# Two modulated transformer layers with convolution, window attention, pooling, feed-forward

A Trainium2 kernel in Tile, and a series of changes to it. Each change is traced through the code, then its result is given.

Each of the two layers normalises the 640 tokens in two halves, modulates them with columns of `mod[l]`, and forms three branches: a gated short convolution, window and context attention, and pooling. `branch` gates and projects each one and adds it into `merged`; `project` applies `w_out` and the residual, and `feed_forward` follows in two parts of 11 blocks. Matmul weights arrive by DMA into `raw`, are split into F32R `hi` and `lo`, and `gemm` accumulates three products per block in PSUM, while ScalarE and VectorE evacuate, normalise and convolve, and GpSimd zeroes padding and subtracts the attention bias from the mask. Activations share the tagged slots of pool `act` (h, mx, qk, vm, yc, tmp and others), and a tile takes its slot at its first write. The framework orders all reads and writes of a tile and gives a slot to the next tile only after the last access of the earlier one.

## The inputs

The reference program's inputs, by name, type and shape:

~~~text
x_prompt: float32 [1, 128, 1024]
x_sample: float32 [1, 512, 1024]
cache_kv: float32 [1, 2, 2, 8, 128, 64]
c: float32 [1, 1024]
c_ctx: float32 [1024]
w_mod: float32 [2, 1024, 6144]
b_mod: float32 [2, 6144]
g_norm1: float32 [2, 1024]
g_norm2: float32 [2, 1024]
w_in: float32 [2, 1024, 6656]
conv_w: float32 [2, 3, 512]
rpb: float32 [2, 8, 15, 31]
pool_w: float32 [2, 4, 128, 128]
pool_scale: float32 [2, 512]
w_branch: float32 [2, 3, 512, 1024]
w_out: float32 [2, 1024, 1024]
ffn_w_up: float32 [2, 1024, 5632]
ffn_conv: float32 [2, 3, 2816]
ffn_w_down: float32 [2, 2816, 1024]
g_final: float32 [1024]
~~~

## The kernel

This version passes the check below.

~~~python
from contextlib import ExitStack
import numpy as np
import concourse.bacc as bacc
import concourse.bass as bass
import concourse.tile as tile
from concourse import mybir
from concourse._compat import with_exitstack
from concourse.bass_utils import run_bass_kernel_spmd
F32 = mybir.dt.float32
F32R = mybir.dt.float32r
AF = mybir.ActivationFunctionType
ALU = mybir.AluOpType
P = 128
D = 1024
KD = D // P
L = 2
NLAT = 512
NCTX = 128
N = NLAT + NCTX
HALF = 320
HL = 256
HC = 64
DFF = 2816
KF = DFF // P
EPS = 1e-6
BIG = 1e30
BAND = (0, 8, 24, 32)
VAR = (0, 1, 1, 2)
NTMP = 8
NRAW = 3
NW = 2
NLEAD = 2
FTAGS = [("qk", 10)] * 10 + [("vm", 9)] * 9 + [("yc", 8)] * 3
VECN = {"b_mod": 48, "g1": 8, "g2": 8, "conv_w": 12, "ffn_conv": 66, "pool_scale": 4, "g_final": 8}
VEC = {}
NVEC = 0
for _name, _n in VECN.items():
    VEC[_name] = NVEC
    NVEC += _n * (1 if _name == "g_final" else 2)
PARTS = ((0, 11), (11, 22))
KSPLIT = (6, 5)
PADW = 644
LAT0, CTX0 = 1, 515
PPW = 672
PLAT0, PCTX0 = 8, 536
def halves(ap, n):
    return ap.rearrange("p (c n) -> p c n", c=2)
@with_exitstack
def hybrid_kernel(ctx: ExitStack, tc: tile.TileContext, a):
    nc = tc.nc
    const = ctx.enter_context(tc.tile_pool(name="const", bufs=1))
    wp = ctx.enter_context(tc.tile_pool(name="wp", bufs=1))
    act = ctx.enter_context(tc.tile_pool(name="act", bufs=1))
    sm = ctx.enter_context(tc.tile_pool(name="sm", bufs=3))
    psm = ctx.enter_context(tc.tile_pool(name="psm", bufs=3, space=bass.MemoryType.PSUM))
    pss = ctx.enter_context(tc.tile_pool(name="pss", bufs=2, space=bass.MemoryType.PSUM))
    dram = ctx.enter_context(tc.tile_pool(name="dram", bufs=1, space=bass.MemoryType.DRAM))
    ident = const.tile([P, P], F32, name="ident")
    nc.scalar.dma_start(ident, a["ident"])
    mask = const.tile([P, 3, 256], F32, name="mask")
    nc.scalar.dma_start(mask, a["mask"])
    ones = const.tile([P, 1], F32, name="ones")
    nc.vector.memset(ones, 1.0)
    bms = []
    for i in range(2):
        t = const.tile([P, 3, 384], F32, name=f"bm{i}")
        nc.gpsimd.memset(t[:, :, 256:384], 0.0)
        bms.append(t)
    vecs = const.tile([P, NVEC], F32, name="vecs")
    for name, n in VECN.items():
        for l in range(1 if name == "g_final" else L):
            o = VEC[name] + l * n
            nc.scalar.dma_start(vecs[:, o:o + n], a[name] if name == "g_final" else a[name][l])
    def vec(name, l, i, n=1):
        o = VEC[name] + l * VECN[name] + i
        return vecs[:, o:o + n]
    mod = [const.tile([P, 48, 2], F32, name=f"mod{l}") for l in range(L)]
    scale1 = [const.tile([P, 2, 8, 2], F32, name=f"scale1_{l}") for l in range(L)]
    xs = dram.tile([P, KD, N], F32, name="xs")
    count = [0]
    def uid(s):
        count[0] += 1
        return f"{s}_{count[0]}"
    def big(tag, bufs, dt=F32):
        return act.tile([P, N], dt, tag=tag, bufs=bufs, name=uid(tag))
    def tmp(dt=F32, width=N):
        t = act.tile([P, PPW], dt, tag="tmp", bufs=NTMP, name=uid("tmp"))
        return t[:, :width]
    def mmps():
        return psm.tile([P, 2, 512], F32, tag="mm", name=uid("mm"))
    def smps():
        return pss.tile([P, 512], F32, tag="ps", name=uid("ps"))
    def block(src, n=1024):
        raw = wp.tile([P, 1024], F32, tag="raw", bufs=NRAW, name=uid("raw"))
        nc.sync.dma_start(raw[:, :n], src)
        hi = wp.tile([P, 1024], F32R, tag="hi", bufs=NW, name=uid("hi"))
        lo = wp.tile([P, 1024], F32R, tag="lo", bufs=NW, name=uid("lo"))
        nc.scalar.copy(hi[:, :n], raw[:, :n])
        nc.vector.tensor_tensor(lo[:, :n], raw[:, :n], hi[:, :n].bitcast(F32), ALU.subtract)
        return hi, lo
    def cols(blk, k, w=P):
        return blk[0][:, k * w:(k + 1) * w], blk[1][:, k * w:(k + 1) * w]
    def gemm(ps, wts, xt, chunks=(0, 1)):
        n = len(wts)
        for k in range(n):
            (wh, wl), (xh, xl) = wts[k], xt[k]
            for c in chunks:
                nc.tensor.matmul(ps[:, c, :HALF], lhsT=wh, rhs=xh[:, c * HALF:(c + 1) * HALF],
                                 start=(k == 0), stop=False)
            for c in chunks:
                nc.tensor.matmul(ps[:, c, :HALF], lhsT=wh, rhs=xl[:, c * HALF:(c + 1) * HALF],
                                 start=False, stop=False)
            for c in chunks:
                nc.tensor.matmul(ps[:, c, :HALF], lhsT=wl, rhs=xh[:, c * HALF:(c + 1) * HALF],
                                 start=False, stop=(k == n - 1))
    def split(src, hi, lo):
        nc.scalar.copy(hi, src)
        nc.vector.tensor_tensor(lo, src, hi.bitcast(F32), ALU.subtract)
    def load_cond():
        out = []
        for name in ("c", "c_ctx"):
            ts = []
            for i in range(2):
                t = big("yc", 8)
                nc.sync.dma_start(t[:, :512], a[name][:, i * 512:(i + 1) * 512].to_broadcast([P, 512]))
                nc.scalar.activation(t[:, :512], t[:, :512], AF.Silu)
                ts.append(t)
            out.append(ts)
        return out
    def mod_block(l, i, cond):
        raw = wp.tile([P, 1024], F32, tag="raw", bufs=NRAW, name=uid("raw"))
        nc.sync.dma_start(raw, a["w_mod"][l, i])
        acc = sm.tile([P, 2, 2], F32, tag="macc", name=uid("macc"))
        scr = tmp(width=512)
        for s in range(2):
            for hf in range(2):
                nc.vector.scalar_tensor_tensor(
                    scr, raw[:, hf * 512:(hf + 1) * 512], 1.0, cond[s][hf][:, :512],
                    ALU.mult, ALU.mult, accum_out=acc[:, s, hf:hf + 1])
        nc.vector.scalar_tensor_tensor(
            mod[l][:, i, :], acc[:, :, 0], vec("b_mod", l, i), acc[:, :, 1], ALU.add, ALU.add)
    def mod_scale(l, which, k):
        i = (1, 4)[which] * 8 + k
        nc.vector.tensor_scalar(scale1[l][:, which, k, :], mod[l][:, i, :], 1.0,
                                vec(("g1", "g2")[which], l, k), ALU.add, ALU.mult)
    def rstd(x, c):
        sl = slice(c * HALF, (c + 1) * HALF)
        acc = None
        for k in range(KD):
            sq = act.tile([P, 384], F32, tag="s", bufs=4, name=uid("sq"))[:, :HALF]
            nc.scalar.activation(sq, x[k][:, sl], AF.Square)
            if acc is None:
                acc = sq
            else:
                nc.vector.tensor_tensor(acc, acc, sq, ALU.add)
        st = smps()
        blks = (0, 128, 192)
        for b, o in enumerate(blks):
            nc.tensor.matmul(st[:, b:b + 1], lhsT=acc[:, o:o + P], rhs=ones, start=True, stop=True)
        v = sm.tile([P, 3], F32, tag="rv", name=uid("rv"))
        r = sm.tile([P, 3], F32, tag="rr", name=uid("rr"))
        t = sm.tile([P, 3], F32, tag="rt", name=uid("rt"))
        nc.vector.tensor_scalar(v, st[:, :3], 1.0 / D, EPS, ALU.mult, ALU.add)
        nc.scalar.activation(t, v, AF.Sqrt)
        nc.vector.reciprocal(r, t)
        nc.vector.tensor_tensor(t, v, r, ALU.mult)
        nc.vector.tensor_tensor(t, t, r, ALU.mult)
        nc.vector.tensor_scalar(t, t, -0.5, 1.5, ALU.mult, ALU.add)
        nc.vector.tensor_tensor(r, r, t, ALU.mult)
        rb = smps()
        for b, (o, w) in enumerate(((0, 128), (128, 128), (256, 64))):
            nc.tensor.matmul(rb[:, o:o + w], lhsT=r[:, b:b + 1].to_broadcast([P, P]),
                             rhs=ident[:, P - w:], start=True, stop=True)
        return rb
    def norm_half(x, c, l, which, h, before=None):
        rb = rstd(x, c)
        for k in range(KD):
            if before is not None:
                before(k)
            t = act.tile([P, 384], F32, tag="s", bufs=4, name=uid("xr"))[:, :HALF]
            nc.vector.tensor_tensor(t, rb[:, :HALF], x[k][:, c * HALF:(c + 1) * HALF], ALU.mult)
            sh = mod[l][:, (0, 3)[which] * 8 + k, :]
            sc = scale1[l][:, which, k, :]
            for s, (o, w) in enumerate(((0, HL), (HL, HC))):
                if s == 1 or k % 2:
                    nc.vector.tensor_scalar(t[:, o:o + w], t[:, o:o + w], sc[:, s:s + 1], sh[:, s:s + 1],
                                            ALU.mult, ALU.add)
                else:
                    nc.scalar.activation(t[:, o:o + w], t[:, o:o + w], AF.Identity,
                                         bias=sh[:, s:s + 1], scale=sc[:, s:s + 1])
            hh, hl = h[k]
            split(t, hh[:, c * HALF:(c + 1) * HALF], hl[:, c * HALF:(c + 1) * HALF])
    def pair_tiles(n, tag, bufs):
        return [(big(tag, bufs, F32R), big(tag, bufs, F32R)) for _ in range(n)]
    def lat(t):
        return t.rearrange("p (c n) -> p c n", c=2)[:, :, 0:HL]
    def ctxv(t):
        return t.rearrange("p (c n) -> p c n", c=2)[:, :, HL:HALF]
    def h2(t, w):
        return t.rearrange("p (c n) -> p c n", c=2)
    def proj_in(l, i, h):
        blk = block(a["w_in"][l, i])
        ps = mmps()
        gemm(ps, [cols(blk, k) for k in range(KD)], h)
        return ps
    def leading(n, src, h, order=(0, 1)):
        blks = [block(src(i)) for i in range(n)]
        pss_ = [mmps() for _ in range(n)]
        for c in order:
            for b, p in zip(blks, pss_):
                gemm(p, [cols(b, k) for k in range(KD)], h, chunks=(c,))
        return pss_
    def padded():
        t = tmp(width=PADW)
        nc.gpsimd.memset(t[:, 0:1], 0.0)
        nc.gpsimd.memset(t[:, 513:515], 0.0)
        nc.gpsimd.memset(t[:, 643:644], 0.0)
        return t
    def pad_views(t):
        return (h2(t[:, LAT0:LAT0 + NLAT], HL), h2(t[:, CTX0:CTX0 + NCTX], HC))
    def dwconv(t, name, l, i, n):
        acc = tmp(width=PADW)
        w = [vec(name, l, j * n + i) for j in range(3)]
        inner = slice(1, PADW - 1)
        nc.scalar.activation(acc[:, inner], t[:, inner], AF.Copy, scale=w[1])
        nc.vector.scalar_tensor_tensor(acc[:, inner], t[:, 0:PADW - 2], w[0], acc[:, inner], ALU.mult, ALU.add)
        nc.vector.scalar_tensor_tensor(acc[:, inner], t[:, 2:PADW], w[2], acc[:, inner], ALU.mult, ALU.add)
        return acc
    def load_x(src):
        out = []
        for k in range(KD):
            t = big("mx", 8)
            nc.sync.dma_start(t, src[:, k, :])
            out.append(t)
        return out
    def qkv(l, h, more):
        qs, ks = [], []
        def evac_q(ps):
            q = big("qk", 10)
            blocked = q[:, 0:NLAT].rearrange("p (j r i) -> p r j i", j=4, i=16)
            for c in range(2):
                nc.scalar.activation(blocked[:, 4 * c:4 * c + 4],
                                     ps[:, c, 0:HL].rearrange("p (r j i) -> p r j i", j=4, i=16), AF.Copy, scale=-0.125)
            nc.scalar.activation(h2(q[:, NLAT:], HC), ps[:, :, HL:HALF], AF.Copy, scale=-0.125)
            qs.append(q)
        def evac_k(ps):
            t = len(ks)
            kt = big("qk", 10)
            nc.scalar.copy(h2(kt[:, :NLAT], HL), ps[:, :, 0:HL])
            nc.scalar.copy(h2(kt[:, NLAT:], HC), ps[:, :, HL:HALF])
            nc.sync.dma_start(a["o_k"][l, t * P:(t + 1) * P, :], kt[:, NLAT:])
            ks.append(kt)
        for p in leading(NLEAD, lambda i: a["w_in"][l, 12 + i], h):
            evac_q(p)
            more()
        for t in range(NLEAD, 4):
            evac_q(proj_in(l, 12 + t, h))
            more()
        for t in range(4):
            evac_k(proj_in(l, 16 + t, h))
            more()
        vps = [mmps() for _ in range(3)]
        for b in range(4):
            blk = block(a["w_v"][l, b])
            for i in range(5):
                o = vps[i // 2][:, i % 2, :]
                tok = slice(i * P, (i + 1) * P)
                for kk in range(2):
                    k = 2 * b + kk
                    wh, wl = cols(blk, kk, 512)
                    xh, xl = h[k]
                    nc.tensor.matmul(o, lhsT=xh[:, tok], rhs=wh, start=(k == 0), stop=False)
                    nc.tensor.matmul(o, lhsT=xh[:, tok], rhs=wl, start=False, stop=False)
                    nc.tensor.matmul(o, lhsT=xl[:, tok], rhs=wh, start=False, stop=(k == KD - 1))
        vn = []
        for i in range(5):
            t = big("mx", 8)
            (nc.scalar.copy if i % 2 else nc.vector.tensor_copy)(t[:, :512], vps[i // 2][:, i % 2, :])
            vn.append(t)
        vb = [[big("vm", 9) for _ in range(2)] for _ in range(4)]
        vc = big("vm", 9)
        nc.sync.dma_start(vc[0:64, :512], vn[2][0:64, :512])
        nc.sync.dma_start(vc[64:128, :512], vn[4][64:128, :512])
        place = ((0, 0), (0, 64), (1, 0), (1, 64), (2, 64), (3, 0), (3, 64), (4, 0))
        for j in range(4):
            for r in range(8):
                ti, po = place[r]
                po += BAND[j]
                nc.sync.dma_start(vb[j][r // 4][(r % 4) * 32:(r % 4) * 32 + 32, :512], vn[ti][po:po + 32, :512])
        nc.sync.dma_start(a["o_v"][l], vc[:, :512])
        return qs, ks, vb, vc
    def softmax(s_ps, w, bias):
        s = act.tile([P, 384], F32, tag="s", bufs=4, name=uid("s"))
        m = sm.tile([P, 1], F32, tag="m", name=uid("m"))
        z = sm.tile([P, 1], F32, tag="z", name=uid("z"))
        if bias is not None:
            nc.vector.tensor_tensor_reduce(s[:, :w], s_ps[:, :w], bias, 1.0, 3e38, ALU.add, ALU.min, accum_out=m)
            src = s[:, :w]
        else:
            nc.vector.tensor_reduce(m, s_ps[:, :w], axis=mybir.AxisListType.X, op=ALU.min)
            src = s_ps[:, :w]
        nc.scalar.activation(s[:, :w], src, AF.Exp, bias=m, scale=-1.0, accum_out=z)
        nc.vector.reciprocal(z, z)
        nc.vector.tensor_scalar(s[:, :w], s[:, :w], z, None, ALU.mult)
        return s
    def attention(l, qs, ks, vb, vc):
        kc = act.tile([P, 4, P], F32, tag="kc", bufs=1, name=uid("kc"))
        nc.sync.dma_start(kc, a["kc"][l])
        vca = act.tile([P, 512], F32, tag="vca", bufs=1, name=uid("vca"))
        nc.sync.dma_start(vca, a["vc"][l])
        ya = []
        for t in range(4):
            yt = tmp()
            for e in range(2):
                bm = bms[e]
                nc.sync.dma_start(bm[:, :, 0:256], a["bias"][l, 2 * t + e])
                nc.gpsimd.tensor_tensor(bm[:, :, 0:256], mask, bm[:, :, 0:256], ALU.subtract)
            for j in range(4):
                pt = act.tile([P, 3, 2, P], F32, tag="pt", bufs=2, name=uid("pt"))
                for e in range(2):
                    hs = slice(e * 64, e * 64 + 64)
                    sp = smps()
                    q = qs[t][hs, j * P:(j + 1) * P]
                    kb = ks[t][hs, 0:NLAT].rearrange("p (r w) -> p r w", w=64)[:, :, BAND[j]:BAND[j] + 32]
                    nc.tensor.matmul(sp[:, 0:256].rearrange("p (r c) -> p r c", c=32), lhsT=q, rhs=kb,
                                     start=True, stop=True)
                    nc.tensor.matmul(sp[:, 256:384], lhsT=q, rhs=kc[hs, t, :], start=True, stop=True)
                    s = softmax(sp, 384, bms[e][:, VAR[j], :])
                    tp = smps()
                    for b in range(3):
                        nc.tensor.transpose(tp[:, b * P:(b + 1) * P], s[:, b * P:(b + 1) * P], ident)
                    nc.scalar.copy(pt[:, :, e, :], tp[:, :384].rearrange("p (b q) -> p b q", b=3))
                y = smps()
                for b in range(3):
                    v = vb[j][b] if b < 2 else vca
                    nc.tensor.matmul(y[:, 0:256], lhsT=v[:, t * P:(t + 1) * P],
                                     rhs=pt[:, b].rearrange("p e q -> p (e q)"), start=(b == 0), stop=(b == 2))
                for e in range(2):
                    hs = slice(e * 64, e * 64 + 64)
                    nc.vector.tensor_copy(
                        yt[hs].rearrange("p (c n) -> p c n", c=2)[:, :, 0:HL]
                        .rearrange("p c (r w) -> p c r w", w=64)[:, :, :, 16 * j:16 * j + 16],
                        y[hs, e * P:(e + 1) * P].rearrange("p (c r i) -> p c r i", c=2, i=16))
            pt = act.tile([P, 3, 2, P], F32, tag="pt", bufs=2, name=uid("pt"))
            for e in range(2):
                hs = slice(e * 64, e * 64 + 64)
                sp = smps()
                nc.tensor.matmul(sp[:, 0:P], lhsT=qs[t][hs, NLAT:N], rhs=ks[t][hs, NLAT:N], start=True, stop=True)
                s = softmax(sp, P, None)
                tp = smps()
                nc.tensor.transpose(tp[:, 0:P], s[:, 0:P], ident)
                nc.scalar.copy(pt[:, 0, e, :], tp[:, 0:P])
            y = smps()
            nc.tensor.matmul(y[:, 0:256], lhsT=vc[:, t * P:(t + 1) * P],
                             rhs=pt[:, 0].rearrange("p e q -> p (e q)"), start=True, stop=True)
            for e in range(2):
                hs = slice(e * 64, e * 64 + 64)
                nc.vector.tensor_copy(ctxv(yt[hs]), h2(y[hs, e * P:(e + 1) * P], HC))
            yh, yl = big("qk", 10, F32R), big("qk", 10, F32R)
            split(yt, yh, yl)
            ya.append((yh, yl))
        return ya
    def short_conv(l, h):
        out = []
        for t in range(4):
            ps = proj_in(l, 4 + t, h)
            cg = tmp()
            nc.scalar.copy(h2(cg, HALF), ps[:, :, :HALF])
            ps = proj_in(l, 8 + t, h)
            pr = padded()
            for dst, src, g in zip(pad_views(pr), (ps[:, :, 0:HL], ps[:, :, HL:HALF]), (lat(cg), ctxv(cg))):
                nc.vector.tensor_tensor(dst, src, g, ALU.mult)
            cv = dwconv(pr, "conv_w", l, t, 4)
            ps = proj_in(l, t, h)
            y = tmp()
            for dst, src, g in zip((lat(y), ctxv(y)), (ps[:, :, 0:HL], ps[:, :, HL:HALF]), pad_views(cv)):
                nc.vector.tensor_tensor(dst, src, g, ALU.mult)
            yh, yl = big("yc", 8, F32R), big("yc", 8, F32R)
            split(y, yh, yl)
            out.append((yh, yl))
        return out
    def pooling(l, h):
        out = []
        pw = block(a["pool_w"][l], 512)
        for g in range(4):
            ps = proj_in(l, 24 + g, h)
            pz = tmp(width=PPW)
            nc.gpsimd.memset(pz[:, 0:PLAT0], 0.0)
            nc.gpsimd.memset(pz[:, PLAT0 + NLAT:PCTX0], 0.0)
            nc.gpsimd.memset(pz[:, PCTX0 + NCTX:PPW], 0.0)
            nc.scalar.copy(h2(pz[:, PLAT0:PLAT0 + NLAT], HL), ps[:, :, 0:HL])
            nc.scalar.copy(h2(pz[:, PCTX0:PCTX0 + NCTX], HC), ps[:, :, HL:HALF])
            s, y = tmp(width=PPW), tmp(width=PPW)
            src, step, width = pz, 1, PPW
            for _ in range(g + 1):
                width -= step
                nc.vector.tensor_tensor(s[:, :width], src[:, :width], src[:, step:step + width], ALU.add)
                src, step, s, y = s, step * 2, y, s
            s, y = y, s[:, :N]
            cn = tmp()
            nc.sync.dma_start(cn, a["inv_cnt"][g])
            half = step // 2
            for v, o, n in ((lat, PLAT0, NLAT), (ctxv, PCTX0, NCTX)):
                nc.vector.tensor_tensor(v(y), h2(s[:, o - half:o - half + n], n // 2), v(cn), ALU.mult)
                nc.vector.tensor_tensor(v(y), v(y), h2(pz[:, o:o + n], n // 2), ALU.subtract)
            dh, dl = tmp(F32R), tmp(F32R)
            split(y, dh, dl)
            ps = mmps()
            gemm(ps, [cols(pw, g)], [(dh, dl)])
            nc.scalar.activation(h2(y, HALF), ps[:, :, :HALF], AF.Copy, scale=vec("pool_scale", l, g))
            yh, yl = big("yc", 8, F32R), big("yc", 8, F32R)
            split(y, yh, yl)
            out.append((yh, yl))
        return out
    def branch(l, b, h, ys, merged, last=False):
        parts = []
        for mp in range(4):
            blk = block(a["w_branch"][l, b, mp])
            for mi in range(2):
                m = 2 * mp + mi
                ps = proj_in(l, 28 + 8 * b + m, h)
                g = tmp()
                nc.scalar.activation(h2(g, HALF), ps[:, :, :HALF], AF.Sigmoid)
                ps = mmps()
                gemm(ps, [cols(blk, mi * 4 + k) for k in range(4)], ys)
                if b == 0:
                    merged.append(big("mx", 8))
                    nc.vector.tensor_tensor(h2(merged[m], HALF), ps[:, :, :HALF], h2(g, HALF), ALU.mult)
                else:
                    nc.vector.tensor_tensor(h2(g, HALF), ps[:, :, :HALF], h2(g, HALF), ALU.mult)
                    nc.vector.tensor_tensor(merged[m], merged[m], g, ALU.add)
                if last:
                    hi, lo = big("yc", 8, F32R), big("vm", 9, F32R)
                    split(merged[m], hi, lo)
                    parts.append((hi, lo))
        return parts
    def residual(l, x, ps, m, part, chunks=(0, 1)):
        gt = mod[l][:, part * 8 + m, :]
        lo, hi = chunks[0], chunks[-1] + 1
        xv = h2(x[m], HALF)[:, lo:hi]
        for s, sl in enumerate((slice(0, HL), slice(HL, HALF))):
            nc.vector.scalar_tensor_tensor(xv[:, :, sl], ps[:, lo:hi, sl], gt[:, s:s + 1], xv[:, :, sl],
                                           ALU.mult, ALU.add)
    def project(l, x, get, part, xt, n_last):
        for m in range(KD - n_last):
            ps = mmps()
            gemm(ps, get(m), xt)
            residual(l, x, ps, m, part)
        if n_last:
            ms = range(KD - n_last, KD)
            blks = {m: get(m) for m in ms}
            pp = {m: mmps() for m in ms}
            for c in range(2):
                for m in ms:
                    gemm(pp[m], blks[m], xt, chunks=(c,))
                    residual(l, x, pp[m], m, part, chunks=(c,))
    def feed_forward(l, x, h, todo):
        lead = leading(NLEAD, lambda i: a["w_up"][l, i], h)
        cond = load_cond()
        for f0, f1 in PARTS:
            gs = []
            for f in range(f0, f1):
                if f < NLEAD:
                    ps = lead[f]
                else:
                    blk = block(a["w_up"][l, f])
                    ps = mmps()
                    gemm(ps, [cols(blk, k) for k in range(KD)], h)
                u = padded()
                for dst, src in zip(pad_views(u), (ps[:, :, 0:HL], ps[:, :, HL:HALF])):
                    nc.scalar.copy(dst, src)
                cv = dwconv(u, "ffn_conv", l, f, KF)
                nc.scalar.activation(cv[:, 1:PADW - 1], cv[:, 1:PADW - 1], AF.Gelu_apprx_tanh)
                blk = block(a["w_up"][l, KF + f])
                ps = mmps()
                gemm(ps, [cols(blk, k) for k in range(KD)], h)
                y = tmp()
                for dst, src, g in zip((lat(y), ctxv(y)), (ps[:, :, 0:HL], ps[:, :, HL:HALF]), pad_views(cv)):
                    nc.vector.tensor_tensor(dst, src, g, ALU.mult)
                i = 2 * (f - f0)
                gh, gl = big(*FTAGS[i], F32R), big(*FTAGS[i + 1], F32R)
                split(y, gh, gl)
                gs.append((gh, gl))
                for _ in range(3):
                    if todo:
                        todo.pop(0)(cond)
            def wdown(m):
                out = []
                k0 = f0
                for n in KSPLIT:
                    blk = block(a["w_down"][l, m, :, k0 * P:(k0 + n) * P], n * P)
                    out += [cols(blk, k) for k in range(n)]
                    k0 += n
                return out
            project(l, x, wdown, 5, gs, 1 if f1 == KF else 0)
    def mods(l, idx):
        def do(i):
            def go(cond):
                mod_block(l, i, cond)
                if i // 8 in (1, 4):
                    mod_scale(l, i // 32, i % 8)
            return go
        return [do(i) for i in idx]
    def layer(l, x):
        h = pair_tiles(KD, "h", 16)
        todo = []
        cond = None
        if l == 0:
            cond = load_cond()
            start = mods(0, [8 * p + k for k in range(KD) for p in (1, 0)])
            def before(k):
                for f in start[2 * k:2 * k + 2]:
                    f(cond)
            norm_half(x, 0, l, 0, h, before)
            todo = mods(0, range(16, 40))
        else:
            norm_half(x, 0, l, 0, h)
        norm_half(x, 1, l, 0, h)
        if l:
            for k in range(KD):
                nc.sync.dma_start(xs[:, k, :], x[k])
        def more():
            for _ in range(3):
                if todo:
                    todo.pop(0)(cond)
        qs, ks, vb, vc = qkv(l, h, more)
        assert not todo
        ya = attention(l, qs, ks, vb, vc)
        merged = []
        branch(l, 0, h, short_conv(l, h), merged)
        branch(l, 2, h, pooling(l, h), merged)
        mh = branch(l, 1, h, ya, merged, last=True)
        x = load_x(xs if l else a["x"])
        def wout(m):
            blk = block(a["w_out"][l, m])
            return [cols(blk, k) for k in range(KD)]
        project(l, x, wout, 2, mh, NLEAD)
        h = pair_tiles(KD, "h", 16)
        for c in range(2):
            norm_half(x, c, l, 1, h)
        todo = mods(l, range(40, 48)) if l == 0 else []
        if l + 1 < L:
            todo += mods(l + 1, range(48))
        feed_forward(l, x, h, todo)
        assert not todo
        return x
    x = load_x(a["x"])
    for l in range(L):
        x = layer(l, x)
    for c in range(2):
        rb = rstd(x, c)
        for k in range(KD):
            t = act.tile([P, 384], F32, tag="s", bufs=4, name=uid("y"))[:, :HALF]
            nc.vector.scalar_tensor_tensor(t, x[k][:, c * HALF:(c + 1) * HALF], vec("g_final", 0, k), rb[:, :HALF],
                                           ALU.mult, ALU.mult)
            nc.sync.dma_start(a["o_y"][:, k, c * HALF:(c + 1) * HALF], t)
def _blocks(w, n):
    lead, (k, m) = w.shape[:-2], w.shape[-2:]
    w = w.reshape(lead + (k // P, P, m // n, n))
    i = len(lead)
    w = w.transpose(tuple(range(i)) + (i + 2, i + 1, i, i + 3))
    return w.reshape(lead + (m // n, P, k // P * n))
def _vector(v):
    return v.reshape(v.shape[0], -1, P).transpose(0, 2, 1)
def _taps(w):
    return w.reshape(L, 3, -1, P).transpose(0, 3, 1, 2).reshape(L, P, -1)
def _tokens(lat, ctx):
    both = np.concatenate([lat.reshape(2, HL, D), ctx.reshape(2, HC, D)], axis=1).reshape(N, D)
    return both.T.reshape(KD, P, N).transpose(1, 0, 2)
def _window_index():
    j = np.array([0, 1, 3])
    cs = np.clip(j * 16 - 8, 0, 32)
    qc = j[:, None] * 16 + np.arange(16)
    kc = cs[:, None] + np.arange(32)
    start = np.clip(qc - 8, 0, 48)
    valid = (kc[:, None, :] >= start[:, :, None]) & (kc[:, None, :] < start[:, :, None] + 16)
    dc = np.clip(kc[:, None, :] - qc[:, :, None] + 15, 0, 30)
    dr = np.arange(8)[None, :] - np.arange(8)[:, None] + 7
    shape = (8, 16, 3, 8, 32)
    dr = np.broadcast_to(dr[:, None, None, :, None], shape)
    dc = np.broadcast_to(dc.transpose(1, 0, 2)[None, :, :, None, :], shape)
    valid = np.broadcast_to(valid.transpose(1, 0, 2)[None, :, :, None, :], shape)
    return dr.reshape(P, 3, 256), dc.reshape(P, 3, 256), np.where(valid, 0.0, BIG).astype(np.float32).reshape(P, 3, 256)
def _inv_counts():
    out = np.zeros((4, N), np.float32)
    for g, w in enumerate((2, 4, 8, 16)):
        cnt = []
        for n in (NLAT, NCTX):
            t = np.arange(n)
            cnt.append(np.clip(t - w // 2 + w, 0, n) - np.clip(t - w // 2, 0, n))
        inv = [(np.float32(1) / c.astype(np.float32)).reshape(2, -1) for c in cnt]
        out[g] = np.concatenate(inv, axis=1).reshape(N)
    return np.broadcast_to(out[:, None, :], (4, P, N))
def kernel(x_prompt, x_sample, cache_kv, c, c_ctx, w_mod, b_mod, g_norm1, g_norm2, w_in, conv_w, rpb, pool_w,
           pool_scale, w_branch, w_out, ffn_w_up, ffn_conv, ffn_w_down, g_final):
    x_prompt, x_sample, cache_kv, rpb, w_branch = (np.asarray(t) for t in (x_prompt, x_sample, cache_kv, rpb, w_branch))
    w_in = np.asarray(w_in)
    dr, dc, mask = _window_index()
    v0 = 3 * 512 + 2 * 512
    ins = {
        "x": _tokens(x_sample[0], x_prompt[0]),
        "c": np.asarray(c).reshape(1, D),
        "c_ctx": np.asarray(c_ctx).reshape(1, D),
        "w_mod": np.asarray(w_mod).transpose(0, 2, 1).reshape(L, 48, P, D),
        "b_mod": _vector(np.asarray(b_mod)),
        "g1": _vector(np.asarray(g_norm1)),
        "g2": _vector(np.asarray(g_norm2)),
        "conv_w": _taps(np.asarray(conv_w)),
        "ffn_conv": _taps(np.asarray(ffn_conv)),
        "pool_scale": _vector(np.asarray(pool_scale)),
        "g_final": _vector(np.asarray(g_final).reshape(1, D))[0],
        "w_in": _blocks(w_in, P),
        "w_v": w_in[:, :, v0:v0 + 512].reshape(L, 4, 2, P, 512).transpose(0, 1, 3, 2, 4).reshape(L, 4, P, 1024),
        "w_branch": _blocks(w_branch, P).reshape(L, 3, 4, 2, P, 512).transpose(0, 1, 2, 4, 3, 5).reshape(L, 3, 4, P, 1024),
        "w_out": _blocks(np.asarray(w_out), P),
        "w_up": _blocks(np.asarray(ffn_w_up), P),
        "w_down": _blocks(np.asarray(ffn_w_down), P),
        "pool_w": np.asarray(pool_w).transpose(0, 2, 1, 3).reshape(L, P, 512),
        "kc": cache_kv[0, :, 0].transpose(0, 1, 3, 2).reshape(L, 4, P, P).transpose(0, 2, 1, 3),
        "vc": cache_kv[0, :, 1].transpose(0, 2, 1, 3).reshape(L, P, 512),
        "bias": rpb[:, :, dr, dc],
        "mask": mask,
        "inv_cnt": _inv_counts(),
        "ident": np.eye(P, dtype=np.float32),
    }
    outs = {"o_y": (P, KD, N), "o_k": (L, 512, P), "o_v": (L, P, 512)}
    nc = bacc.Bacc("TRN2", target_bir_lowering=False, num_devices=1)
    arrays, aps = {}, {}
    for name, v in ins.items():
        v = np.ascontiguousarray(v)
        arrays["in_" + name] = v
        aps[name] = nc.dram_tensor("in_" + name, v.shape, mybir.dt.from_np(v.dtype), kind="ExternalInput").ap()
    for name, shape in outs.items():
        aps[name] = nc.dram_tensor(name, shape, F32, kind="ExternalOutput").ap()
    with tile.TileContext(nc) as tc:
        hybrid_kernel(tc, aps)
    r = run_bass_kernel_spmd(nc, [arrays], core_ids=[0]).results[0]
    y = r["o_y"].transpose(2, 1, 0).reshape(2, HALF, D)
    y_sample = np.ascontiguousarray(y[:, :HL]).reshape(1, NLAT, D)
    y_prompt = np.ascontiguousarray(y[:, HL:]).reshape(1, NCTX, D)
    k = r["o_k"].reshape(L, 8, 64, NCTX).transpose(0, 1, 3, 2)
    v = r["o_v"].reshape(L, NCTX, 8, 64).transpose(0, 2, 1, 3)
    kv = np.ascontiguousarray(np.stack([k, v], axis=1))[None]
    return y_prompt, y_sample, kv
~~~

## The check

Each version is built for the chip and then run in the instruction-level simulator with its race detector on. The run must end, and the outputs must be finite and agree with the reference within bounds. A version can fail by a data race (a PSUM bank conflict among them), a semaphore race, a deadlock, NaN or inf, wrong values, a read of memory that it has not written, or a refusal by the build. The simulator fills memory that was never written with NaN and refuses most reads of bytes that still belong to an earlier tile. Tile gives a tile its slot at its first write; tiles of one tag take their slots in the order in which the code first writes them, while other ready work may be reordered; a deadlock over slots is found when the kernel is built.

## Change 1, to the kernel above

~~~diff
--- before.py
+++ after.py
@@ -26,7 +26,7 @@
 BIG = 1e30
 BAND = (0, 8, 24, 32)
 VAR = (0, 1, 1, 2)
-NTMP = 8
+NTMP = 5
 NRAW = 3
 NW = 2
 NLEAD = 2
@@ -127,16 +127,19 @@
                 ts.append(t)
             out.append(ts)
         return out
-    def mod_block(l, i, cond):
-        raw = wp.tile([P, 1024], F32, tag="raw", bufs=NRAW, name=uid("raw"))
-        nc.sync.dma_start(raw, a["w_mod"][l, i])
+    def mod_block(l, i, cond, first):
         acc = sm.tile([P, 2, 2], F32, tag="macc", name=uid("macc"))
-        scr = tmp(width=512)
-        for s in range(2):
-            for hf in range(2):
-                nc.vector.scalar_tensor_tensor(
-                    scr, raw[:, hf * 512:(hf + 1) * 512], 1.0, cond[s][hf][:, :512],
-                    ALU.mult, ALU.mult, accum_out=acc[:, s, hf:hf + 1])
+        for hf in range(2):
+            if first:
+                raw = big("vm", 9)
+            else:
+                raw = act.tile([P, 768], F32, tag="pt", bufs=2, name=uid("mraw"))
+            raw = raw[:, :512]
+            nc.sync.dma_start(raw, a["w_mod"][l, i, :, hf * 512:(hf + 1) * 512])
+            for s in range(2):
+                scr = big("yt", 1)
+                nc.vector.scalar_tensor_tensor(scr[:, :512], raw, 1.0, cond[s][hf][:, :512],
+                                               ALU.mult, ALU.mult, accum_out=acc[:, s, hf:hf + 1])
         nc.vector.scalar_tensor_tensor(
             mod[l][:, i, :], acc[:, :, 0], vec("b_mod", l, i), acc[:, :, 1], ALU.add, ALU.add)
     def mod_scale(l, which, k):
@@ -233,7 +236,7 @@
             nc.sync.dma_start(t, src[:, k, :])
             out.append(t)
         return out
-    def qkv(l, h, more):
+    def qkv(l, h):
         qs, ks = [], []
         def evac_q(ps):
             q = big("qk", 10)
@@ -252,13 +255,10 @@
             ks.append(kt)
         for p in leading(NLEAD, lambda i: a["w_in"][l, 12 + i], h):
             evac_q(p)
-            more()
         for t in range(NLEAD, 4):
             evac_q(proj_in(l, 12 + t, h))
-            more()
         for t in range(4):
             evac_k(proj_in(l, 16 + t, h))
-            more()
         vps = [mmps() for _ in range(3)]
         for b in range(4):
             blk = block(a["w_v"][l, b])
@@ -310,7 +310,7 @@
         nc.sync.dma_start(vca, a["vc"][l])
         ya = []
         for t in range(4):
-            yt = tmp()
+            yt = big("yt", 1)
             for e in range(2):
                 bm = bms[e]
                 nc.sync.dma_start(bm[:, :, 0:256], a["bias"][l, 2 * t + e])
@@ -403,12 +403,12 @@
             for v, o, n in ((lat, PLAT0, NLAT), (ctxv, PCTX0, NCTX)):
                 nc.vector.tensor_tensor(v(y), h2(s[:, o - half:o - half + n], n // 2), v(cn), ALU.mult)
                 nc.vector.tensor_tensor(v(y), v(y), h2(pz[:, o:o + n], n // 2), ALU.subtract)
-            dh, dl = tmp(F32R), tmp(F32R)
+            dh, dl = big("g", 2, F32R), big("g", 2, F32R)
             split(y, dh, dl)
             ps = mmps()
             gemm(ps, [cols(pw, g)], [(dh, dl)])
             nc.scalar.activation(h2(y, HALF), ps[:, :, :HALF], AF.Copy, scale=vec("pool_scale", l, g))
-            yh, yl = big("yc", 8, F32R), big("yc", 8, F32R)
+            yh, yl = big("vm", 9, F32R), big("vm", 9, F32R)
             split(y, yh, yl)
             out.append((yh, yl))
         return out
@@ -419,7 +419,7 @@
             for mi in range(2):
                 m = 2 * mp + mi
                 ps = proj_in(l, 28 + 8 * b + m, h)
-                g = tmp()
+                g = big("g", 2)
                 nc.scalar.activation(h2(g, HALF), ps[:, :, :HALF], AF.Sigmoid)
                 ps = mmps()
                 gemm(ps, [cols(blk, mi * 4 + k) for k in range(4)], ys)
@@ -456,7 +456,7 @@
                     residual(l, x, pp[m], m, part, chunks=(c,))
     def feed_forward(l, x, h, todo):
         lead = leading(NLEAD, lambda i: a["w_up"][l, i], h)
-        cond = load_cond()
+        cond = load_cond() if any(todo) else None
         for f0, f1 in PARTS:
             gs = []
             for f in range(f0, f1):
@@ -481,9 +481,6 @@
                 gh, gl = big(*FTAGS[i], F32R), big(*FTAGS[i + 1], F32R)
                 split(y, gh, gl)
                 gs.append((gh, gl))
-                for _ in range(3):
-                    if todo:
-                        todo.pop(0)(cond)
             def wdown(m):
                 out = []
                 k0 = f0
@@ -492,11 +489,13 @@
                     out += [cols(blk, k) for k in range(n)]
                     k0 += n
                 return out
+            for f in todo[f1 == KF]:
+                f(cond)
             project(l, x, wdown, 5, gs, 1 if f1 == KF else 0)
-    def mods(l, idx):
+    def mods(l, idx, first=False):
         def do(i):
             def go(cond):
-                mod_block(l, i, cond)
+                mod_block(l, i, cond, first)
                 if i // 8 in (1, 4):
                     mod_scale(l, i // 32, i % 8)
             return go
@@ -507,7 +506,7 @@
         cond = None
         if l == 0:
             cond = load_cond()
-            start = mods(0, [8 * p + k for k in range(KD) for p in (1, 0)])
+            start = mods(0, [8 * p + k for k in range(KD) for p in (1, 0)], True)
             def before(k):
                 for f in start[2 * k:2 * k + 2]:
                     f(cond)
@@ -519,16 +518,15 @@
         if l:
             for k in range(KD):
                 nc.sync.dma_start(xs[:, k, :], x[k])
-        def more():
-            for _ in range(3):
-                if todo:
-                    todo.pop(0)(cond)
-        qs, ks, vb, vc = qkv(l, h, more)
-        assert not todo
+        qs, ks, vb, vc = qkv(l, h)
+        for f in todo:
+            f(cond)
         ya = attention(l, qs, ks, vb, vc)
         merged = []
-        branch(l, 0, h, short_conv(l, h), merged)
-        branch(l, 2, h, pooling(l, h), merged)
+        yc = short_conv(l, h)
+        yp = pooling(l, h)
+        branch(l, 0, h, yc, merged)
+        branch(l, 2, h, yp, merged)
         mh = branch(l, 1, h, ya, merged, last=True)
         x = load_x(xs if l else a["x"])
         def wout(m):
@@ -538,11 +536,8 @@
         h = pair_tiles(KD, "h", 16)
         for c in range(2):
             norm_half(x, c, l, 1, h)
-        todo = mods(l, range(40, 48)) if l == 0 else []
-        if l + 1 < L:
-            todo += mods(l + 1, range(48))
+        todo = (mods(0, range(40, 48)) if l == 0 else [], mods(l + 1, range(48)) if l + 1 < L else [])
         feed_forward(l, x, h, todo)
-        assert not todo
         return x
     x = load_x(a["x"])
     for l in range(L):
~~~

The change cuts NTMP to 5, moves several temporaries to tags yt, g, vm and pt, runs the mod_block calls in groups, and calls pooling before the first branch. Two things are to be checked: whether pooling's yh and yl find vm slots while short_conv's outputs hold yc, and whether every mod and scale1 column is written before norm_half or residual reads it.

Tag vm has nine slots, filled in `qkv` by eight vb tiles and vc. Their last readers are attention's matmuls and the `a["o_v"]` DMA, none of which needs pooling, so pooling's 4 * 2 = 8 tiles fit afterwards. `short_conv` holds all eight yc slots until `branch(l, 0, h, yc, merged)`; layer 0's four cond tiles leave yc after the loop before `attention`. The last branch takes hi from yc and lo from vm, freed by branches 0 and 2. In tmp a pooling trip needs pz, s, y and cn, four of five. Pool act loses 3 * 2688 = 8064 bytes and gains 3 * 2560 = 7680.

In layer 0 `before(k)` writes columns 8+k and k and scale1 entry k before norm 1 uses them. `mods(0, range(16, 40))` runs before attention, ahead of the `w_out` residual (16..23) and norm 2 (24..39). `todo[f1 == KF]` is list 0 at f1 = 11, so 40..47 precede the first `project(l, x, wdown, 5, ...)`. List 1 writes all 48 columns of layer 1 before layer 1 begins.

Verdict: it passes the check.

Result: the version passed the check.

## Change 2, on top of change 1

~~~diff
--- before.py
+++ after.py
@@ -316,7 +316,7 @@
                 nc.sync.dma_start(bm[:, :, 0:256], a["bias"][l, 2 * t + e])
                 nc.gpsimd.tensor_tensor(bm[:, :, 0:256], mask, bm[:, :, 0:256], ALU.subtract)
             for j in range(4):
-                pt = act.tile([P, 3, 2, P], F32, tag="pt", bufs=2, name=uid("pt"))
+                pt = act.tile([P, 768], F32, tag="pt", bufs=2, name=uid("pt")).rearrange("p (b e q) -> p b e q", b=3, e=2)
                 for e in range(2):
                     hs = slice(e * 64, e * 64 + 64)
                     sp = smps()
@@ -341,7 +341,7 @@
                         yt[hs].rearrange("p (c n) -> p c n", c=2)[:, :, 0:HL]
                         .rearrange("p c (r w) -> p c r w", w=64)[:, :, :, 16 * j:16 * j + 16],
                         y[hs, e * P:(e + 1) * P].rearrange("p (c r i) -> p c r i", c=2, i=16))
-            pt = act.tile([P, 3, 2, P], F32, tag="pt", bufs=2, name=uid("pt"))
+            pt = act.tile([P, 768], F32, tag="pt", bufs=2, name=uid("pt")).rearrange("p (b e q) -> p b e q", b=3, e=2)
             for e in range(2):
                 hs = slice(e * 64, e * 64 + 64)
                 sp = smps()
@@ -456,7 +456,7 @@
                     residual(l, x, pp[m], m, part, chunks=(c,))
     def feed_forward(l, x, h, todo):
         lead = leading(NLEAD, lambda i: a["w_up"][l, i], h)
-        cond = load_cond() if any(todo) else None
+        cond = load_cond() if todo else None
         for f0, f1 in PARTS:
             gs = []
             for f in range(f0, f1):
@@ -489,8 +489,9 @@
                     out += [cols(blk, k) for k in range(n)]
                     k0 += n
                 return out
-            for f in todo[f1 == KF]:
-                f(cond)
+            if f1 == KF:
+                for f in todo:
+                    f(cond)
             project(l, x, wdown, 5, gs, 1 if f1 == KF else 0)
     def mods(l, idx, first=False):
         def do(i):
@@ -536,7 +537,9 @@
         h = pair_tiles(KD, "h", 16)
         for c in range(2):
             norm_half(x, c, l, 1, h)
-        todo = (mods(0, range(40, 48)) if l == 0 else [], mods(l + 1, range(48)) if l + 1 < L else [])
+        todo = mods(l, range(40, 48)) if l == 0 else []
+        if l + 1 < L:
+            todo += mods(l + 1, range(48))
         feed_forward(l, x, h, todo)
         return x
     x = load_x(a["x"])
~~~

The change views pt through a flat tile, joins the two todo lists into one, and runs that list in feed_forward only when f1 == KF. Two things are to be checked: whether the columns of mod[l] that residual reads in each project call are written before that call, and whether load_cond supplies cond whenever todo holds work.

In layer 0 `mod[0]` is filled in three groups. `start` writes columns 0 to 15 and the loop after `qkv` writes 16 to 39. Columns 40 to 47 are written only by the first eight functions of the list `todo` handed to `feed_forward`. PARTS is ((0, 11), (11, 22)) and KF is 2816 / 128 = 22.

On the first trip f1 = 11, so `if f1 == KF:` skips the list and `project(l, x, wdown, 5, gs, 1 if f1 == KF else 0)` follows. For m = 0, `residual` takes `gt = mod[l][:, part * 8 + m, :]` with 5 * 8 + 0 = 40, and its `scalar_tensor_tensor` reads `gt[:, 0:1]` as the scalar. No earlier instruction has written that column; the writer stands on the second trip, and dependency tracking makes that write wait for this read.

`load_cond` is in order: in layer 0 `todo` has 8 + 48 entries and cond is loaded, and in layer 1 it is empty and nothing calls on cond. The read of column 40 of `mod[0]` meets memory never written.

Verdict: it reads memory that it has not written, or goes out of bounds.

Result: the version read memory that it had not written, or went out of bounds.

~~~text
RuntimeError: Attempt to read data for sbuf tensor mod0_99 (id: 12) accessed memory that's uninitialized
~~~

## Change 3, on top of change 1

~~~diff
--- before.py
+++ after.py
@@ -316,7 +316,7 @@
                 nc.sync.dma_start(bm[:, :, 0:256], a["bias"][l, 2 * t + e])
                 nc.gpsimd.tensor_tensor(bm[:, :, 0:256], mask, bm[:, :, 0:256], ALU.subtract)
             for j in range(4):
-                pt = act.tile([P, 3, 2, P], F32, tag="pt", bufs=2, name=uid("pt"))
+                pt = act.tile([P, 768], F32, tag="pt", bufs=2, name=uid("pt")).rearrange("p (b e q) -> p b e q", b=3, e=2)
                 for e in range(2):
                     hs = slice(e * 64, e * 64 + 64)
                     sp = smps()
@@ -341,7 +341,7 @@
                         yt[hs].rearrange("p (c n) -> p c n", c=2)[:, :, 0:HL]
                         .rearrange("p c (r w) -> p c r w", w=64)[:, :, :, 16 * j:16 * j + 16],
                         y[hs, e * P:(e + 1) * P].rearrange("p (c r i) -> p c r i", c=2, i=16))
-            pt = act.tile([P, 3, 2, P], F32, tag="pt", bufs=2, name=uid("pt"))
+            pt = act.tile([P, 768], F32, tag="pt", bufs=2, name=uid("pt")).rearrange("p (b e q) -> p b e q", b=3, e=2)
             for e in range(2):
                 hs = slice(e * 64, e * 64 + 64)
                 sp = smps()
@@ -408,7 +408,7 @@
             ps = mmps()
             gemm(ps, [cols(pw, g)], [(dh, dl)])
             nc.scalar.activation(h2(y, HALF), ps[:, :, :HALF], AF.Copy, scale=vec("pool_scale", l, g))
-            yh, yl = big("vm", 9, F32R), big("vm", 9, F32R)
+            yh, yl = big("yc", 8, F32R), big("yc", 8, F32R)
             split(y, yh, yl)
             out.append((yh, yl))
         return out
@@ -419,7 +419,7 @@
             for mi in range(2):
                 m = 2 * mp + mi
                 ps = proj_in(l, 28 + 8 * b + m, h)
-                g = big("g", 2)
+                g = tmp()
                 nc.scalar.activation(h2(g, HALF), ps[:, :, :HALF], AF.Sigmoid)
                 ps = mmps()
                 gemm(ps, [cols(blk, mi * 4 + k) for k in range(4)], ys)
~~~

The change views pt through a flat tile, returns pooling's yh and yl to tag yc, and takes branch's g from tmp. Two things are to be checked: whether the yc slots that pooling needs are released by reads that do not themselves wait on pooling, and whether the five tmp slots cover g together with the temporaries of pooling live around it.

`short_conv` writes yh and yl for four t: 4 * 2 = 8 tiles, all eight yc slots. Their last readers are the matmuls of `gemm(ps, [cols(blk, mi * 4 + k) for k in range(4)], ys)` in `branch(l, 0, h, yc, merged)`, which the code places after `yp = pooling(l, h)`. Pooling's first yh therefore waits for branch 0.

Each pooling trip writes pz, s, y and cn to tmp. pz, s and cn end by the last subtraction, but y lives until `split(y, yh, yl)`. Trips 0 and 1 each leave a y waiting; trip 2 adds pz, s and y, making five of five, and its cn waits. Branch's g stands later in the tag's order.

Without cn, trip 2 cannot form dh, so its gemm's mm tile stays unwritten, and trip 3's `proj_in` mm tile comes after it in that tag's order. The two hi slots are held by pw, needed through trip 3's gemm, and by trip 3's w_in block. Branch 0's `blk` gets no hi slot, its gemm cannot read ys, and no yc slot is released: the circle closes.

Verdict: it deadlocks.

Result: the version deadlocked.

~~~text
DeadlockException: Deadlock detected!
Tile yc_760_3147 (needed by I-3149, InstTensorCopy from kernel.py::117) is waiting for a slot of tag 'yc' of pool 'act' (bufs=8); all of that tag's slots are held by yc_690_2503, yc_691_2504, yc_708_2687, yc_709_2688, yc_726_2871, yc_727_2872, yc_744_3055, yc_745_3056.
Tile hi_802_3417 (needed by I-3419, InstTensorCopy from kernel.py::98) is waiting for a slot of tag 'hi' of pool 'wp' (bufs=2); all of that tag's slots are held by hi_747_3061, hi_789_3328.
Tile tmp_782_3304 (needed by I-3305, InstDMACopy from kernel.py::401) is waiting for a slot of tag 'tmp' of pool 'act' (bufs=5); all of that tag's slots are held by tmp_755_3127, tmp_767_3212, tmp_779_3293, tmp_780_3299, tmp_781_3300.
[cut]
~~~

## Change 4, on top of change 1

~~~diff
--- before.py
+++ after.py
@@ -316,7 +316,7 @@
                 nc.sync.dma_start(bm[:, :, 0:256], a["bias"][l, 2 * t + e])
                 nc.gpsimd.tensor_tensor(bm[:, :, 0:256], mask, bm[:, :, 0:256], ALU.subtract)
             for j in range(4):
-                pt = act.tile([P, 3, 2, P], F32, tag="pt", bufs=2, name=uid("pt"))
+                pt = act.tile([P, 768], F32, tag="pt", bufs=2, name=uid("pt")).rearrange("p (b e q) -> p b e q", b=3, e=2)
                 for e in range(2):
                     hs = slice(e * 64, e * 64 + 64)
                     sp = smps()
@@ -341,7 +341,7 @@
                         yt[hs].rearrange("p (c n) -> p c n", c=2)[:, :, 0:HL]
                         .rearrange("p c (r w) -> p c r w", w=64)[:, :, :, 16 * j:16 * j + 16],
                         y[hs, e * P:(e + 1) * P].rearrange("p (c r i) -> p c r i", c=2, i=16))
-            pt = act.tile([P, 3, 2, P], F32, tag="pt", bufs=2, name=uid("pt"))
+            pt = act.tile([P, 768], F32, tag="pt", bufs=2, name=uid("pt")).rearrange("p (b e q) -> p b e q", b=3, e=2)
             for e in range(2):
                 hs = slice(e * 64, e * 64 + 64)
                 sp = smps()
@@ -456,7 +456,7 @@
                     residual(l, x, pp[m], m, part, chunks=(c,))
     def feed_forward(l, x, h, todo):
         lead = leading(NLEAD, lambda i: a["w_up"][l, i], h)
-        cond = load_cond() if any(todo) else None
+        cond = load_cond() if todo else None
         for f0, f1 in PARTS:
             gs = []
             for f in range(f0, f1):
~~~

The change views pt through a flat tile and makes feed_forward call load_cond on the truth of the tuple todo instead of any(todo). Two things are to be checked: whether the yc tiles that load_cond writes get and release their slots in a layer whose two lists are empty, and whether the rearranged pt view addresses the elements that the transposes' copies and the matmuls expect.

In layer 1 `todo` is `([], [])`, a tuple of length two, so `load_cond() if todo else None` loads. Four yc tiles are each written by a DMA and by Silu in place over `[:, :512]`. The eight yc slots were held by the hi tiles of `mh`, read by the `w_out` project that comes earlier and waits on nothing here. Each part of `feed_forward` takes three yc tiles from `FTAGS`, so part one needs 4 + 3 = 7 slots of 8. The cond tiles have no access after Silu and are released there; part one's three are released by its `project`. Both inner lists are empty, so cond has no use in this layer.

The view has q = 768 / 6 = 128 and steps 256, 128 and 1 for b, e and q. The copy into `pt[:, :, e, :]` writes runs of 128 at 256*b + 128*e. The matmul on `pt[:, b]` reads the 256 columns from 256*b, which are e = 0 and then e = 1. Context attention writes and reads only b = 0. Each element read is one the copies wrote.

Verdict: it passes the check.

Result: the version passed the check.

## Change 5, on top of change 4

~~~diff
--- before.py
+++ after.py
@@ -403,7 +403,7 @@
             for v, o, n in ((lat, PLAT0, NLAT), (ctxv, PCTX0, NCTX)):
                 nc.vector.tensor_tensor(v(y), h2(s[:, o - half:o - half + n], n // 2), v(cn), ALU.mult)
                 nc.vector.tensor_tensor(v(y), v(y), h2(pz[:, o:o + n], n // 2), ALU.subtract)
-            dh, dl = big("g", 2, F32R), big("g", 2, F32R)
+            dh, dl = tmp(F32R), tmp(F32R)
             split(y, dh, dl)
             ps = mmps()
             gemm(ps, [cols(pw, g)], [(dh, dl)])
@@ -456,7 +456,7 @@
                     residual(l, x, pp[m], m, part, chunks=(c,))
     def feed_forward(l, x, h, todo):
         lead = leading(NLEAD, lambda i: a["w_up"][l, i], h)
-        cond = load_cond() if todo else None
+        cond = load_cond() if any(todo) else None
         for f0, f1 in PARTS:
             gs = []
             for f in range(f0, f1):
~~~

The change takes pooling's dh and dl from tmp instead of tag g and restores any(todo) as the condition for load_cond. Two things are to be checked: whether dh and dl find tmp slots among five while y and the other temporaries of pooling are live, and whether cond is loaded in every layer where a function in todo uses it.

A pooling trip first writes pz, s, y and cn (in trip 0 cn comes before y), and then dh and dl. `split(y, dh, dl)` reads all of y, so it runs after both `ALU.subtract` instructions. By then s and cn have had their last read in the multiplies and pz its last in the subtractions. Before dh, four of five slots are in use; afterwards only y, dh and dl are live, three of five.

The next trip's pz and s can take the other two. Its y waits for a release from the three, and none of them depends on that trip: dh and dl end with `gemm(ps, [cols(pw, g)], [(dh, dl)])`, and y ends with `split(y, yh, yl)` into vm. Tag vm has nine slots for pooling's eight tiles, and its earlier tiles were read in attention.

For cond, layer 0 passes lists of 8 and 48 functions, so `any(todo)` is true and `load_cond` runs before either part. Layer 1 passes two empty lists, so cond is None and `for f in todo[f1 == KF]` makes no call. Every function that reads cond receives loaded tiles.

Verdict: it passes the check.

Result: the version passed the check.

## Change 6, to the kernel above

~~~diff
--- before.py
+++ after.py
@@ -412,7 +412,7 @@
             split(y, yh, yl)
             out.append((yh, yl))
         return out
-    def branch(l, b, h, ys, merged, last=False):
+    def branch(l, b, h, ys, merged):
         parts = []
         for mp in range(4):
             blk = block(a["w_branch"][l, b, mp])
@@ -429,7 +429,7 @@
                 else:
                     nc.vector.tensor_tensor(h2(g, HALF), ps[:, :, :HALF], h2(g, HALF), ALU.mult)
                     nc.vector.tensor_tensor(merged[m], merged[m], g, ALU.add)
-                if last:
+                if b == 2:
                     hi, lo = big("yc", 8, F32R), big("vm", 9, F32R)
                     split(merged[m], hi, lo)
                     parts.append((hi, lo))
@@ -528,8 +528,8 @@
         ya = attention(l, qs, ks, vb, vc)
         merged = []
         branch(l, 0, h, short_conv(l, h), merged)
-        branch(l, 2, h, pooling(l, h), merged)
-        mh = branch(l, 1, h, ya, merged, last=True)
+        branch(l, 1, h, pooling(l, h), merged)
+        mh = branch(l, 2, h, ya, merged)
         x = load_x(xs if l else a["x"])
         def wout(m):
             blk = block(a["w_out"][l, m])
~~~

The change calls branch with index 1 for pooling and index 2 for attention, and replaces the last argument with the test b == 2. Two things are to be checked: whether index b selects, in w_branch and in the gate blocks of w_in, the weights belonging to the ys passed, and whether b == 2 splits merged only once all three contributions are added.

Inside `branch` the index b does two jobs: `block(a["w_branch"][l, b, mp])` picks the projection and `proj_in(l, 28 + 8 * b + m, h)` picks the gate. The host's reshape to (L, 3, 4, ...) keeps the axis of three in the caller's order. The version it starts from passes with 0 for `short_conv`, 2 for `pooling` and 1 for `ya`, which is also the order of the sections in w_in: convolution blocks 0 to 11, attention 12 to 23, pooling 24 to 27.

Here pooling's output gets projection 1 and gate blocks 36 to 43, and attention's output gets projection 2 and gate blocks 44 to 51. All shapes fit, so the instructions run, but two of the three terms in `merged` are products of mismatched operands.

The test `b == 2` holds its place. The calls come as 0, 1, 2; b = 0 creates `merged[m]`, b = 1 adds, and b = 2 adds before `split(merged[m], hi, lo)`. The sum is complete but made of wrong terms, and the `w_out` residual carries it into x of both layers.

Verdict: it gives wrong values.

Result: the version gave wrong values.

~~~text
output 0 (1, 128, 1024): relative error 1.187e+00 (under 2e-2 is asked for); farthest at (0, 120, 871): 40.86555480957031 for -27.150985717773438
output 1 (1, 512, 1024): relative error 1.170e+00 (under 2e-2 is asked for); farthest at (0, 390, 469): 57.06645965576172 for -40.31024169921875
output 2 (1, 2, 2, 8, 128, 64): relative error 7.494e-01 (under 2e-2 is asked for); farthest at (0, 1, 0, 4, 34, 48): 9.371066093444824 for -4.832222938537598
~~~
